# A change to a kernel

A Trainium2 kernel in Tile. Each change is traced through the code before it is run; then its result is given, and at the end why.

## The inputs

From the reference program:

~~~python
D_MODEL = 1024
BATCH = 1
SEQ = 128
DEPTH = 2
DEC_BATCH = 1
DEC_SEQ = 1024
PAST_LEN = 256
GRID_W = 64
RET_H = 4
RET_DK = 64
RET_DV = 64
RET_W = RET_H * RET_DV
DIFF_H = 4
DIFF_DH = 64
DIFF_DV = 2 * DIFF_DH
DIFF_W = DIFF_H * DIFF_DV
HG_H = 4
HG_DK = 64
HG_DV = 64
HG_W = HG_H * HG_DV
MIX_W = RET_W + DIFF_W + HG_W
SPLIT_SIZES = (RET_H * RET_DK, RET_H * RET_DK, RET_W, RET_W,
               DIFF_H * 2 * DIFF_DH, DIFF_H * 2 * DIFF_DH, DIFF_W, DIFF_W,
               HG_H * HG_DK, HG_H * HG_DK, HG_H * HG_DK, HG_W, HG_W)
IN_W = sum(SPLIT_SIZES)
RET_CHUNK = 64
HG_CHUNK = 32
QBLOCK = 128
ROPE_BASE = 10000.0
EPS = 1e-6
kernel_name = 'hybrid_diffusion_parallel_heads_step'
_drawn_inputs = setup_inputs
def setup_inputs(seed: int = 0) -> dict:
    key = jax.random.key(seed)
    ks = jax.random.split(key, 20)
    f32 = jnp.float32
    nrm = lambda k, shape: jax.random.normal(k, shape, f32)
    ret_base = jnp.log(2.0 ** (5.0 + jnp.arange(RET_H, dtype=f32)) - 1.0)
    return {
        'x_prompt': nrm(ks[0], (BATCH, SEQ, D_MODEL)),
        'x_sample': nrm(ks[1], (DEC_BATCH, DEC_SEQ, D_MODEL)),
        'c': nrm(ks[2], (DEC_BATCH, D_MODEL)),
        'c_ctx': nrm(ks[3], (D_MODEL,)),
        'cache_diff_k': nrm(ks[4], (DEC_BATCH, DEPTH, PAST_LEN, DIFF_H, 2, DIFF_DH)),
        'cache_diff_v': nrm(ks[5], (DEC_BATCH, DEPTH, PAST_LEN, DIFF_H, DIFF_DV)),
        'state_ret_fwd': 0.3 * nrm(ks[6], (DEC_BATCH, DEPTH, RET_H, RET_DK, RET_DV)),
        'state_ret_bwd': 0.3 * nrm(ks[7], (DEC_BATCH, DEPTH, RET_H, RET_DK, RET_DV)),
        'state_hgrn_fwd': 0.3 * nrm(ks[8], (DEC_BATCH, DEPTH, HG_H, HG_DK, HG_DV)),
        'state_hgrn_bwd': 0.3 * nrm(ks[9], (DEC_BATCH, DEPTH, HG_H, HG_DK, HG_DV)),
        'norm_g': 1.0 + 0.02 * nrm(ks[10], (DEPTH, D_MODEL)),
        'w_ada': 0.5 * D_MODEL ** -0.5 * nrm(ks[11], (DEPTH, D_MODEL, 3 * D_MODEL)),
        'b_ada': 0.02 * nrm(ks[12], (DEPTH, 3 * D_MODEL)),
        'w_in': D_MODEL ** -0.5 * nrm(ks[13], (DEPTH, D_MODEL, IN_W)),
        'w_out': MIX_W ** -0.5 * nrm(ks[14], (DEPTH, MIX_W, D_MODEL)),
        'ret_decay_logit': ret_base[None, None, :] + 0.1 * nrm(ks[15], (DEPTH, 2, RET_H)),
        'diff_qn_g': 1.0 + 0.02 * nrm(ks[16], (DEPTH, DIFF_DH)),
        'diff_kn_g': 1.0 + 0.02 * nrm(ks[17], (DEPTH, DIFF_DH)),
        'diff_lambda': 0.1 * nrm(ks[18], (DEPTH, 4, DIFF_DH)),
        'hgrn_lb_logit': 1.0 + 0.1 * nrm(ks[19], (DEPTH, HG_W)),
    }
def setup_inputs(seed=0):
    import zlib
    import numpy as np
    out = dict(_drawn_inputs(seed))
    spreads = {}
    factors = {'cache_diff_k': 3.21,
     'cache_diff_v': 2.875,
     'state_ret_fwd': 8.0,
     'state_ret_bwd': 8.0,
     'state_hgrn_fwd': 61.018,
     'state_hgrn_bwd': 56.8,
     'diff_qn_g': 23.644,
     'diff_kn_g': 7.919,
     'diff_lambda': 2.717}
    for name, (base, spread) in spreads.items():
        noise = np.random.default_rng([zlib.crc32(name.encode()), seed]).standard_normal(out[name].shape)
        drawn = base * np.exp(spread * noise) if base else spread * noise
        out[name] = jnp.asarray(drawn.astype(out[name].dtype))
    for name, factor in factors.items():
        out[name] = (out[name] * factor).astype(out[name].dtype)
    return out
~~~

## The kernel

This version passes the check below. Parts that the changes do not touch are left out, as marked.

~~~python
import math
from contextlib import ExitStack, contextmanager
import concourse.bass as bass
import concourse.tile as tile
from concourse import mybir
from concourse._compat import with_exitstack
from concourse.masks import make_identity
F32 = mybir.dt.float32
F32R = mybir.dt.float32r
U8 = mybir.dt.uint8
AF = mybir.ActivationFunctionType
ALU = mybir.AluOpType
AX = mybir.AxisListType
MUL, ADD, SUB, MIN, MAX = ALU.mult, ALU.add, ALU.subtract, ALU.min, ALU.max
P = 128
D = 1024
KT = D // P
NL = 8
NT = NL + 1
CTX = NL
DEPTH = 2
EPS = 1e-6
# ... lines 23 to 35 stand in the diff
    tc: tile.TileContext,
    x_prompt, x_sample, c, c_ctx, cache_diff_k, cache_diff_v,
    state_ret_fwd, state_ret_bwd, state_hgrn_fwd, state_hgrn_bwd,
    norm_g, w_ada, b_ada, w_in, w_out, ret_decay_logit,
    diff_qn_g, diff_kn_g, diff_lambda, hgrn_lb_logit,
    rope_tab, ret_tab, level_mask,
    y_prompt, y_sample, new_cache_k, new_cache_v, new_ret_f, new_ret_b, new_hg_f, new_hg_b,
):
    nc = tc.nc
    pool = lambda name, bufs, space=None: ctx.enter_context(
        tc.tile_pool(name=name, bufs=bufs, **({"space": space} if space else {})))
    const = pool("const", 1)
    lay = pool("lay", 1)
    htp = pool("ht", NG)
    wp = pool("wp", 5)
    rawp = pool("raw", 3)
    evp = pool("ev", 2)
# ... lines 53 to 61 stand in the diff
        with tc.tile_pool(name=name, bufs=1, reuse_waits="tile") as sp:
            scope["pool"] = sp
            yield
            scope.pop("pool")
    def buf(tag, width, bufs):
        return scope["pool"].tile([P, width], F32, tag=tag, name=tag, bufs=bufs)
    def r(ap):
        return ap.bitcast(F32R)
    def small(w, who):
        return smp.tile([P, w], F32, tag=f"{who}{w}", name=f"{who}{w}")
    def psum_t():
        return pst.tile([P, 512], F32, tag="t", name="pt")
    def psum_s():
        return pss.tile([P, 512], F32, tag="s", name="ps_s")
    def bc(ap, shape):
        return ap.broadcast_to(shape)
    def hi_lo(hi, lo, src, eng=None):
        nc.scalar.copy(r(hi), src)
        (eng or nc.gpsimd).tensor_tensor(out=r(lo), in0=src, in1=hi, op=SUB)
    def rstd(ss, w, inv, who):
        v = small(w, who)
        nc.vector.tensor_scalar(out=v, in0=ss, scalar1=inv, scalar2=EPS, op0=MUL, op1=ADD)
        y = small(w, who)
        nc.scalar.activation(out=y, in_=v, func=AF.Ln)
        nc.scalar.activation(out=y, in_=y, func=AF.Exp, scale=-0.5)
# ... lines 87 to 90 left out
        nc.vector.scalar_tensor_tensor(out=o, in0=t, scalar=1.5, in1=y, op0=ADD, op1=MUL)
        return o
    def sigmoid(out, src, tmp=None):
        tmp = out if tmp is None else tmp
        nc.scalar.activation(out=tmp, in_=src, func=AF.Abs)
        nc.scalar.activation(out=tmp, in_=tmp, func=AF.Exp, scale=-1.0)
        nc.scalar.activation(out=tmp, in_=tmp, func=AF.Ln, bias=1.0)
        nc.vector.scalar_tensor_tensor(out=out, in0=src, scalar=0.0, in1=tmp, op0=MIN, op1=SUB)
# ... lines 99 to 103 left out
    ident = const.tile([P, P], F32, name="ident")
    make_identity(nc, ident)
    def as_columns(name, sources):
        n = sum(w for _, w in sources)
        rows = buf("rows", P, 2)
        o = 0
        for src, w in sources:
            nc.sync.dma_start(rows[o:o + w], src)
            o += w
        pt = psum_t()
        nc.tensor.transpose(pt[:, 0:n], rows[0:n, :], ident[0:n, 0:n])
        cols = const.tile([P, n], F32, name=name)
        nc.vector.tensor_copy(cols, pt[:, 0:n])
# ... lines 117 to 123 left out
    cols = as_columns("cols", [(norm_g.rearrange("l (k p) -> (l k) p", p=P), 16),
                               (b_ada.rearrange("l (k p) -> (l k) p", p=P), 48),
                               (hgrn_lb_logit.rearrange("l (k p) -> (l k) p", p=P), 4)])
    gcol = cols[:, 0:16].rearrange("p (l k) -> p l k", l=2)
    bcol = cols[:, 16:64].rearrange("p (l s k) -> p l s k", l=2, s=3)
    lbl = cols[:, 64:68].rearrange("p (l k) -> p l k", l=2)
    A_col, B_col, gate_dram, mods = {}, {}, {}, {}
# ... lines 131 to 138 stand in the diff
            nc.tensor.matmul(pt[:, 2 * j:2 * j + 2], lhsT=rows[0:nr, j * P:(j + 1) * P], rhs=sel[0:nr], start=True, stop=True)
        if l not in mods:
            mods[l] = const.tile([P, 16, 2], F32, name=f"mod{l}")
        nc.vector.tensor_copy(mods[l][:, j0:j0 + n // P].rearrange("p a b -> p (a b)"), pt[:, 0:n // P * 2])
    def ada_finish(l):
        mod = mods[l]
        B = const.tile([P, KT, 2], F32, name=f"B{l}")
        nc.vector.tensor_tensor(out=B, in0=mod[:, 0:8], in1=bc(bcol[:, l, 0].unsqueeze(2), [P, KT, 2]), op=ADD)
        A = const.tile([P, KT, 2], F32, name=f"A{l}")
        nc.vector.tensor_tensor(out=A, in0=mod[:, 8:16], in1=bc(bcol[:, l, 1].unsqueeze(2), [P, KT, 2]), op=ADD)
        nc.vector.scalar_tensor_tensor(out=A, in0=A, scalar=1.0, in1=bc(gcol[:, l].unsqueeze(2), [P, KT, 2]),
                                       op0=ADD, op1=MUL)
        A_col[l], B_col[l] = A, B
    def ada_product(weights):
        n, ws = weights
        ps = psd.tile([P, 512], F32, tag="d", name="pd")
        for kt in range(KT):
# ... lines 156 to 162 stand in the diff
        _, (lw, c0, c1) = blk
        n = c1 - c0
        rows = ada_product(weights)
        if c0 < 2 * D:
            ada_columns(lw, c0 // P, rows, n, 4)
            if c1 == 2 * D:
# ... lines 169 to 178 stand in the diff
    def ada_first():
        H = 512
        for half in range(2):
            banks = [psum_s() for _ in range(2)]
            for kt in range(KT):
                raw = buf("x", D, 11)
                nc.sync.dma_start(raw, w_ada[0, kt * P:(kt + 1) * P, half * D:(half + 1) * D])
                for b, ps in enumerate(banks):
                    w = buf("adhl", 2 * H, 3).rearrange("p (a n) -> p a n", a=2)
                    hi_lo(w[:, 0], w[:, 1], raw[:, b * H:(b + 1) * H], nc.vector)
# ... lines 189 to 191 left out
            for b, ps in enumerate(banks):
                rows = buf("adr", H, 1)
                nc.scalar.copy(rows[0:4], ps[0:4, :])
                ada_columns(0, half * KT + b * H // P, rows, H, 4)
# ... lines 196 to 198 left out
    GATE_BLOCKS = [(0, 3), (3, 6), (6, 8)]
    OUT_BLOCKS = [(0, 384), (384, 768), (768, 1024)]
    def runs(starts):
        out = []
        for i, c0 in enumerate(starts):
            if out and out[-1][1] + out[-1][2] == c0:
                out[-1][2] += P
            else:
                out.append([i * P, c0, P])
        return out
    def block_source(l, blk):
        kind, i = blk
        if kind == "ad":
            lw, c0, c1 = i
            return c1 - c0, lambda kp: [(0, w_ada[lw, kp * 256:(kp + 1) * 256, c0:c1])]
        if kind == "wo":
            c0, c1 = OUT_BLOCKS[i]
            return c1 - c0, lambda kp: [(0, w_out[l, MIX_ROWS[2 * kp]:MIX_ROWS[2 * kp] + 256, c0:c1])]
        w = w_in[l]
        if kind == "gt":
            k0, k1 = GATE_BLOCKS[i]
            rs = runs(GATE_COLS[k0:k1])
            return (k1 - k0) * P, lambda kp: [(o, w[kp * 256:(kp + 1) * 256, c0:c0 + n]) for o, c0, n in rs]
        if kind == "hv":
            return 256, lambda kp: [(0, w[kp * 256:(kp + 1) * 256, 3840:4096])]
        base, step = {"hg": (3072, 256), "at": (1024, 512), "rt": (0, 256)}[kind]
        return 384, lambda kp: [(a * P, w[kp * 256:(kp + 1) * 256, base + a * step + i * P:base + a * step + (i + 1) * P])
                                for a in range(3)]
    def load_weights(l, blk):
        out = []
        n, source = block_source(l, blk)
        for kp in range(4):
            raw = rawp.tile([P, 2, WN], F32, tag="raw", name="raw")
            for o, src in source(kp):
                nc.sync.dma_start(raw[:, :, o:o + src.shape[1]], src.rearrange("(two p) n -> p two n", p=P))
            w = wp.tile([P, 2, 2, WN], F32, tag="w", name="w")
            nc.scalar.copy(r(w[:, 0, :, 0:n]), raw[:, :, 0:n])
            nc.gpsimd.tensor_tensor(out=r(w[:, 1, :, 0:n]), in0=raw[:, :, 0:n], in1=w[:, 0, :, 0:n], op=SUB)
            out.append(w)
        return n, out
    def dense_t(hTg, weights, a):
        n, ws = weights
        ps = psd.tile([P, 512], F32, tag="d", name="pd")
        for kt in range(KT):
            w = ws[kt // 2]
            wh, wl = r(w[:, 0, kt % 2, a * P:(a + 1) * P]), r(w[:, 1, kt % 2, a * P:(a + 1) * P])
            xh, xl = r(hTg[:, kt, 0]), r(hTg[:, kt, 1])
# ... lines 246 to 251 left out
        ps = psd.tile([P, 512], F32, tag="d", name="pd")
# ... lines 253 to 260 left out
    def token_slot(tiles, t):
        g, i = divmod(t, GT)
# ... lines 263 to 265 left out
    def normalise(x):
        sq = buf("nsq", D, 1)
        ss = small(1, "h")
        nc.scalar.activation(out=sq, in_=x, func=AF.Square, accum_out=ss)
        rs = rstd(ss, 1, 1.0 / D, "h")
        nc.vector.tensor_scalar(out=x, in0=x, scalar1=rs[:, 0:1], scalar2=None, op0=MUL)
    def make_hT(l, t, x, hTs):
        cond = 1 if t == CTX else 0
        sq = buf("sq", D, 2)
        hT = token_slot(hTs, t)
        for hf in range(2):
            ps = psum_t()
            for j in range(4):
                kt = 4 * hf + j
                nc.tensor.transpose(ps[:, j * P:(j + 1) * P], x[:, kt * P:(kt + 1) * P], ident)
            for j in range(4):
                kt = 4 * hf + j
                nc.vector.tensor_scalar(out=sq[:, kt * P:(kt + 1) * P], in0=ps[:, j * P:(j + 1) * P],
                                        scalar1=A_col[l][:, kt, cond:cond + 1], scalar2=B_col[l][:, kt, cond:cond + 1],
# ... lines 285 to 291 stand in the diff
        nc.vector.tensor_tensor(out=dst, in0=src, in1=cb, op=MUL)
        t2 = evp.tile([P, n, 64], F32, tag="t2", name="t2")
        xs = src.rearrange("p n (x h i) -> p n x h i", x=2, h=2)
        ts = t2.rearrange("p n (x h i) -> p n x h i", x=2, h=2)
# ... lines 296 to 308 stand in the diff
        nc.scalar.copy(z[:, 256:384], ps[:, 256:384])
# ... lines 310 to 325 stand in the diff
            q = evp.tile([P, 4, 64], F32, tag="zsq", name="zsq")
            nc.vector.tensor_copy(q.rearrange("p a b -> p (a b)"), ps[:, 0:256])
            nc.scalar.copy(z[:, 256:384], ps[:, 256:384])
            rope(z[:, 0:256].rearrange("p (a b) -> p a b", a=4), q, t, nc.gpsimd)
        else:
            nc.scalar.copy(z, ps[:, 0:384])
        spill_out((l, "rt", p), t, z, 384)
    def epilogue_hgrn_v(l, t, ps):
        z = evp.tile([P, 384], F32, tag="z", name="z")
        nc.vector.tensor_copy(z[:, 0:256], ps[:, 0:256])
        spill_out((l, "hv"), t, z[:, 0:256], 256)
    def epilogue_gate(l, i, t, ps):
        k0, k1 = GATE_BLOCKS[i]
        n = (k1 - k0) * P
        z = evp.tile([P, 384], F32, tag="z", name="z")
        sigmoid(z[:, 0:n], ps[:, 0:n])
        nc.vector.tensor_tensor(out=z[:, 0:n], in0=z[:, 0:n], in1=ps[:, 0:n], op=MUL)
        if i == 0:
            gates[t] = dram.tile([P, D], F32, name=f"gt{l}_{t}")
        nc.sync.dma_start(gates[t][:, k0 * P:k1 * P], z[:, 0:n])
    mixed, gates = {}, {}
    def mixed_out(l, t, kt, src):
        if l not in mixed:
            mixed[l] = dram.tile([NT, P, D], F32, name=f"mx{l}")
        nc.sync.dma_start(mixed[l][t:t + src.shape[1], :, kt * P:(kt + 1) * P].rearrange("t p n -> p t n"), src)
    def make_mT(l, t, mTs):
        g, m = buf("mg", D, 2), buf("mm", D, 2)
# ... lines 353 to 355 left out
        for hf in range(2):
            c = slice(hf * 512, (hf + 1) * 512)
            nc.gpsimd.tensor_tensor(out=g[:, c], in0=g[:, c], in1=m[:, c], op=MUL)
            pt = psum_t()
            for j in range(4):
                o = (4 * hf + j) * P
# ... lines 362 to 425 stand in the diff
                                     accum_out=s[:, m:m + 1])
                e.append(em)
            nc.vector.reciprocal(out=r1, in_=s)
            w2 = small(1, "s")
            nc.vector.scalar_tensor_tensor(out=w2, in0=r1[:, 1:2], scalar=s[:, 0:1], in1=nlam, op0=MUL, op1=MUL)
            nc.vector.scalar_tensor_tensor(out=e[0][:, 0:nk], in0=e[1][:, 0:nk], scalar=w2[:, 0:1],
                                           in1=e[0][:, 0:nk], op0=MUL, op1=ADD)
            return e[0]
        def values(tiles, us, r1):
# ... lines 435 to 441 stand in the diff
                pt = psum_t()
                for a, j in enumerate(js):
                    for b, u in enumerate(us):
                        nc.tensor.transpose(pt[:, a * W + b * P:a * W + (b + 1) * P], u[:, j * P:(j + 1) * P], ident)
                m = len(js) * W
                wt = buf("wt", 1024, 2).rearrange("p (a n) -> p a n", a=2)
# ... lines 448 to 469 stand in the diff
            md = ou[:, 256:512].rearrange("p (b n) -> p b n", b=2)
            nc.vector.tensor_tensor(out=md[:, 0:nq], in0=pt[:, 0:W].rearrange("p (b n) -> p b n", b=nq),
                                    in1=bc(y.unsqueeze(2), [P, nq, P]), op=MUL)
            mixed_out(l, tiles[0], 2 + h, md[:, 0:nq])
        order = (CTX, 0, 1, 2, 3, 4, 5, 6, 7)
        qTs = {t: queries(t) for t in order[0:2]}
        pending = None
        for tiles in ((CTX,), (0, 1), (2, 3), (4, 5), (6, 7)):
            r1 = small(4, "r").rearrange("p (b m) -> p b m", m=2)
            us = []
            for b, t in enumerate(tiles):
                us.append(scores(t, qTs.pop(t), r1[:, b]))
                ahead = order.index(t) + 2
                if ahead < NT:
                    qTs[order[ahead]] = queries(order[ahead])
            if pending:
                values(*pending)
            pending = (tiles, us, r1)
        values(*pending)
    def products(dst, K, qview):
        for hh in range(2):
            pr = slice(64 * hh, 64 * hh + 64)
            pt = psum_s()
            for i in range(GT):
                nc.tensor.matmul(pt[:, i * P:(i + 1) * P], lhsT=K[pr, i * P:(i + 1) * P], rhs=qview(pr, i),
                                 start=True, stop=True)
            dst(hh, pt[:, 0:GW])
    def state_updates(g, ktok, v):
        ps = psum_t()
        for d in range(2):
            for i in range(GT):
                for hh in range(2):
                    c = (d * GT + i) * 64
                    o = (g * GT + i) * P + 64 * hh
                    nc.tensor.matmul(ps[64 * hh:64 * hh + 64, c:c + 64], lhsT=ktok(d, i, hh), rhs=v[:, o:o + 64],
                                     start=True, stop=True)
        U = buf("U", GW, 3).rearrange("p (d t n) -> p d t n", d=2, t=GT)
        nc.scalar.copy(U.rearrange("p d t n -> p (d t n)"), ps[:, 0:GW])
        return U
    def recurrence_outputs(l, p, kt, U, dec, QQ, A, v, init, outs):
        S = buf("S", 2 * NL * P, 1).rearrange("p (d t n) -> p d t n", d=2, t=NL)
        nc.gpsimd.memset(S, 0.0)
        for d in range(2):
            for hh in range(2):
                pr = slice(64 * hh, 64 * hh + 64)
                nc.sync.dma_start(S[pr, d, 0 if d == 0 else NL - 1, pr], init[d][0, l, 2 * p + hh])
            nc.sync.dma_start(outs[d][0, l, 2 * p:2 * p + 2].rearrange("h d e -> (h d) e"), U[NG - 1][:, d, GT - 1])
        for step in range(NL - 1):
            for d in range(2):
                t, nt = (step, step + 1) if d == 0 else (NL - 1 - step, NL - 2 - step)
                for hh in range(2):
                    pr = slice(64 * hh, 64 * hh + 64)
                    nc.vector.scalar_tensor_tensor(out=S[pr, d, nt, pr], in0=S[pr, d, t, pr], scalar=dec(d, t)[pr],
                                                   in1=U[t // GT][pr, d, t % GT], op0=MUL, op1=ADD)
        md = buf("md", TW, 1).rearrange("p (t n) -> p t n", t=NT)
        for ts in ((0, 1, 2, 3), (4, 5, 6, 7), (CTX,)):
            ps = psum_s()
            for a, t in enumerate(ts):
                g, i = divmod(t, GT)
                if t < CTX:
                    for d in range(2):
                        nc.tensor.matmul(ps[:, a * P:(a + 1) * P], lhsT=QQ[g][:, 1 - d, i * P:(i + 1) * P], rhs=S[:, d, t],
                                         start=(d == 0), stop=False, skip_group_check=True)
                for hh in range(2):
                    c, o = a * P + 64 * hh, t * P + 64 * hh
                    nc.tensor.matmul(ps[:, c:c + 64], lhsT=A[g][:, hh, i * P:(i + 1) * P], rhs=v[:, o:o + 64],
                                     start=(t == CTX), stop=True, skip_group_check=True)
# ... lines 537 to 540 left out
    def head_norm(dst, ps):
        n = ps.shape[1]
        sq = buf("osq", 512, 1)[:, 0:n * 64].rearrange("p (a b) -> p a b", b=64)
        nc.scalar.activation(out=sq, in_=ps, func=AF.Square)
        ss = small(8, "o")
        nc.vector.tensor_reduce(out=ss[:, 0:n], in_=sq, axis=AX.X, op=ADD)
        y = rstd(ss[:, 0:n], n, 1.0 / 64, "o")
        nc.vector.tensor_tensor(out=dst, in0=ps, in1=bc(y.unsqueeze(2), [P, n, 64]), op=MUL)
    def load_v(key, c0):
        v = buf("v", TW, 1)
        for t in range(NT):
            nc.sync.dma_start(v[:, t * P:(t + 1) * P], spill[key + (t,)][:, c0:c0 + P])
        return v
    def ret_tables(lg, lgc):
        rt = buf("rt", 896, 1)
        nc.sync.dma_start(rt[:, 0:640], ret_tab[:, 0:640])
        rel, up_, lo_ = rt[:, 0:128], rt[:, 128:256], rt[:, 256:384]
# ... lines 558 to 572 left out
    def ret_mixer(l, p, tab, DT, qtab):
# ... lines 574 to 576 left out
        for g in range(NG):
# ... lines 578 to 593 left out
            for d in range(2):
                nc.gpsimd.tensor_tensor(out=Qg[:, 1 - d].rearrange("p (t n) -> p t n", n=P),
                                        in0=qk[:, 0].rearrange("p (t n) -> p t n", n=P),
                                        in1=bc(qtab[:, p, d].unsqueeze(1), [P, GT, P]), op=MUL)
            Ag = buf("A", 2 * GW, 4).rearrange("p (a n) -> p a n", a=2)
            def decayed(hh, pa):
                nc.vector.tensor_tensor(out=Ag[:, hh].rearrange("p (t n) -> p t n", n=P),
                                        in0=pa.rearrange("p (t n) -> p t n", n=P),
                                        in1=bc(DT[:, 2 * p + hh].unsqueeze(1), [P, GT, P]), op=MUL)
            products(decayed, qk[:, 1], lambda pr, i: qk[pr, 0, i * P:(i + 1) * P])
            U.append(state_updates(g, lambda d, i, hh: kt_[:, d, i, 64 * hh:64 * hh + 64], v))
            QQ.append(Qg)
            A.append(Ag)
        recurrence_outputs(l, p, 6 + p, U, lambda d, t: sdec[:, p, d:d + 1], QQ, A, v,
                           (state_ret_fwd, state_ret_bwd), (new_ret_f, new_ret_b))
    def strided(t, off, dims, pr=slice(0, P)):
        a = t[pr]
        return bass.AP(a.tensor, a.offset + off, [list(a.ap[0])] + dims)
    def hgrn_gates(l, p, g, weights):
# ... lines 613 to 618 left out
        ps = dense_t(hT[g], weights, 0)
        with tc.high_priority(HP):
            nc.scalar.mul(q, ps, 0.125)
        if l > 0:
            nc.vector.tensor_scalar(out=F, in0=F, scalar1=oml[:, p:p + 1], scalar2=lb[:, p:p + 1], op0=MUL, op1=ADD)
        KK = buf("KK", 2 * GW, 3).rearrange("p (d n) -> p d n", d=2)
        QQ = buf("QQ", 2 * GW, 4).rearrange("p (d n) -> p d n", d=2)
        nc.vector.tensor_scalar(out=KK, in0=F, scalar1=-1.0, scalar2=1.0, op0=MUL, op1=ADD)
# ... lines 627 to 629 left out
        nc.gpsimd.tensor_tensor(out=Kd, in0=KK[:, 0], in1=KK[:, 1], op=ADD)
        A = buf("A", 2 * GW, 4).rearrange("p (a n) -> p a n", a=2)
        products(lambda hh, pt: nc.scalar.copy(A[:, hh], pt), Kd, lambda pr, i: q[pr, i * P:(i + 1) * P])
        return F, KK, QQ, A
    def hgrn_levels(l, p, g, F, KK, QQ, A):
        tot = F
        for level in range(7):
# ... lines 637 to 640 left out
            nc.scalar.copy(Kc.rearrange("p (n two h) -> p n two h", two=2, h=h), strided(KK, 0, half))
            def masked(hh, pt):
                nc.vector.copy_predicated(out=A[:, hh].rearrange("p (a b) -> p a b", b=P),
                                          mask=bc(lmask[:, level].unsqueeze(1), [P, GT, P]),
                                          data=pt.rearrange("p (a b) -> p a b", b=P))
            products(masked, Kc, lambda pr, i: strided(QQ, i * P, [[2 * h, P // (2 * h)], [GW + h, 2], [1, h]], pr))
            tt = [tot[:, d].rearrange("p (n two) -> p n two", two=2) for d in range(2)]
            for eng, arr, side, idx, d, src in ((nc.vector, QQ, 1, 1, 0, 0), (nc.gpsimd, KK, 0, 0, 0, 1),
                                                (nc.vector, QQ, 0, 0, 1, 1), (nc.gpsimd, KK, 1, 1, 1, 0)):
                a = arr[:, idx].rearrange("p (n two h) -> p n two h", two=2, h=h)[:, :, side]
                eng.tensor_tensor(out=a, in0=a, in1=bc(tt[d][:, :, src].unsqueeze(2), [P, n, h]), op=MUL)
# ... lines 652 to 656 left out
    def hgrn_update(g, KK, v):
        ktok = []
        for d in range(2):
            pt = psum_t()
            for i in range(GT):
                nc.tensor.transpose(pt[:, i * P:(i + 1) * P], KK[:, d, i * P:(i + 1) * P], ident)
            k = buf("ktok", GW, 2)
            nc.scalar.copy(k, pt[:, 0:GW])
# ... lines 665 to 670 stand in the diff
        if g == 0:
            prefetch(l, 1 + p)
# ... lines 673 to 678 stand in the diff
        pair["tot"].append(tot)
        pair["QQ"].append(QQ)
        pair["A"].append(A)
        yield
        if g == NG - 1:
            tots = pair["tot"]
            recurrence_outputs(l, p, p, pair["U"], lambda d, t: tots[t // GT][:, d, t % GT:t % GT + 1], pair["QQ"],
                               pair["A"], pair["v"], (state_hgrn_fwd, state_hgrn_bwd), (new_hg_f, new_hg_b))
    def staggered(units, gap):
        waiting, active, rounds = list(units), [], 0
        while waiting or active:
            if waiting and rounds % gap == 0:
                active.append(waiting.pop(0))
# ... lines 692 to 695 left out
    def hgrn_mixers(l):
        pairs = [{"U": [], "tot": [], "QQ": [], "A": []} for _ in range(2)]
        staggered([hgrn_unit(l, p, g, pairs[p]) for p in range(2) for g in range(NG)], HG_GAP)
    def layer_tables(l):
# ... lines 700 to 702 left out
        nc.sync.dma_start(x, ret_decay_logit[l].rearrange("(o a) b -> o (a b)", o=1).broadcast_to([P, 8]))
        e = lay.tile([P, 8], F32, name="lge")
        nc.scalar.activation(out=e, in_=x, func=AF.Abs)
        nc.scalar.activation(out=e, in_=e, func=AF.Exp, scale=-1.0)
        nc.scalar.activation(out=e, in_=e, func=AF.Ln, bias=1.0)
        lg = lay.tile([P, 8], F32, name="lg")
        nc.vector.scalar_tensor_tensor(out=lg, in0=x, scalar=0.0, in1=e, op0=MIN, op1=SUB)
# ... lines 710 to 719 left out
        nc.scalar.activation(out=sdec, in_=lgc, func=AF.Exp, scale=128.0)
        gq = lay.tile([P, 2, 64], F32, name="gq")
        nc.sync.dma_start(gq[:, 0], diff_qn_g[l:l + 1].broadcast_to([P, 64]))
        nc.sync.dma_start(gq[:, 1], diff_kn_g[l:l + 1].broadcast_to([P, 64]))
        nc.vector.tensor_scalar(out=gq[:, 0], in0=gq[:, 0], scalar1=0.125, scalar2=None, op0=MUL)
        lam_init = 0.8 - 0.6 * math.exp(-0.3 * l)
        lp = evp.tile([P, 384], F32, tag="z", name="lp")[:, 0:256]
        nc.sync.dma_start(lp, diff_lambda[l].rearrange("(o a) b -> o (a b)", o=1).broadcast_to([P, 256]))
        lpv = lp.rearrange("p (a b n) -> p a b n", a=2, b=2)
        pr = evp.tile([P, 2, 64], F32, tag="zsq", name="lpp")
        nc.vector.tensor_tensor(out=pr, in0=lpv[:, :, 0], in1=lpv[:, :, 1], op=MUL)
        s2 = lay.tile([P, 2], F32, name="lam2")
        nc.vector.tensor_reduce(out=s2, in_=pr, axis=AX.X, op=ADD)
        nc.scalar.activation(out=s2, in_=s2, func=AF.Exp)
        nlam = lay.tile([P, 1], F32, name="nlam")
        nc.vector.scalar_tensor_tensor(out=nlam, in0=s2[:, 1:2], scalar=-lam_init, in1=s2[:, 0:1], op0=ADD, op1=SUB)
        return (lg, lgc, kdec, sdec), gq, nlam, lam_init
    x1 = {}
    def x_source(l, t):
        if l == 0:
            return x_prompt[0] if t == CTX else x_sample[0, t * P:(t + 1) * P]
        return x1[t]
# ... lines 742 to 752 stand in the diff
        elif l + 1 < DEPTH:
            nxt.append(load_weights(l + 1, blocks[l + 1][0]))
    ada_first()
    nxt, xs = [], []
    for t in range(NT):
        xt = buf("x", D, 11)
        nc.sync.dma_start(xt, x_source(0, t))
        normalise(xt)
        xs.append(xt)
        if t == 1:
            prefetch(0, -1)
    cs = const.tile([P, NL, 2, 64], F32, name="cs")
    nc.sync.dma_start(cs, rope_tab)
    lmask = const.tile([P, 7, P], U8, name="lmask")
    lmf = buf("x", D, 11)[:, 0:7 * P].rearrange("p (a b) -> p a b", a=7)
# ... lines 768 to 770 left out
    for t in range(NT):
# ... lines 772 to 775 left out
    nc.vector.tensor_tensor(out=lbe, in0=lbl, in1=bc(lbm.unsqueeze(1), [P, 2, 2]), op=SUB)
    nc.scalar.activation(out=lbe, in_=lbe, func=AF.Exp)
    lbs = const.tile([P, 2], F32, name="lbs")
    nc.vector.tensor_tensor(out=lbs, in0=lbe[:, 0], in1=lbe[:, 1], op=ADD)
    nc.vector.reciprocal(out=lbs, in_=lbs)
    nc.vector.tensor_tensor(out=lbe, in0=lbe, in1=bc(lbs.unsqueeze(1), [P, 2, 2]), op=MUL)
    lb = const.tile([P, 2], F32, name="lb")
    nc.vector.tensor_tensor(out=lb, in0=lbe[:, 0], in1=lbe[:, 1], op=ADD)
    nc.vector.tensor_tensor(out=lb, in0=lb, in1=lbe[:, 0], op=SUB)
    oml = const.tile([P, 2], F32, name="oml")
    nc.vector.tensor_scalar(out=oml, in0=lb, scalar1=-1.0, scalar2=1.0, op0=MUL, op1=ADD)
    boot.__exit__(None, None, None)
    scope.clear()
    def project(l, bi, xh=None):
# ... lines 790 to 795 stand in the diff
            return
        if kind == "wo":
# ... lines 798 to 813 stand in the diff
                        epilogue_gate(l, i, t, ps)
            else:
                cond = 1 if t == CTX else 0
                xt = buf("x", D, 3)
                dst = xt[:, c0:c1]
                nc.sync.dma_start(dst, x_source(l, t)[:, c0:c1])
                y = evp.tile([P, 384], F32, tag="z", name="yo")
                nc.vector.tensor_tensor(out=y[:, 0:n], in0=ps[:, 0:n], in1=gv[:, cond], op=MUL)
                nc.vector.tensor_tensor(out=dst, in0=dst, in1=y[:, 0:n], op=ADD)
                if l + 1 < DEPTH:
                    if i == 0:
                        xh[t] = dram.tile([P, D], F32, name=f"x{l}_{t}")
                    nc.sync.dma_start(xh[t][:, c0:c1], dst)
                    if i == 2:
                        nc.sync.dma_start(xt[:, 0:c0], xh[t][:, 0:c0])
                        normalise(xt)
                        make_hT(l + 1, t, xt, hT_next)
                else:
                    o = y_prompt[0] if t == CTX else y_sample[0, t * P:(t + 1) * P]
# ... lines 833 to 838 stand in the diff
            project(l, 0)
            hgrn_mixers(l)
# ... lines 841 to 856 stand in the diff
            for bi in range(len(blocks[l]) - 3, len(blocks[l])):
                project(l, bi, xh)
        x1, hT = xh, hT_next
_INS = ['x_prompt', 'x_sample', 'c', 'c_ctx', 'cache_diff_k', 'cache_diff_v', 'state_ret_fwd', 'state_ret_bwd',
        'state_hgrn_fwd', 'state_hgrn_bwd', 'norm_g', 'w_ada', 'b_ada', 'w_in', 'w_out', 'ret_decay_logit',
# ... lines 862 to 865 left out
def _constants():
# ... lines 867 to 871 left out
    for x, pos in enumerate((t // 64, t % 64)):
# ... lines 873 to 876 left out
    rope = np.ascontiguousarray(tab.reshape(8, 128, 2, 64).transpose(1, 0, 2, 3))
# ... lines 878 to 890 left out
    return {'rope_tab': rope, 'ret_tab': ret, 'level_mask': mask}
def kernel(**inputs):
# ... lines 893 to 901 left out
    for name, a in feed.items():
        arrays[f"in_{name}_dram"] = a
        args.append(nc.dram_tensor(f"in_{name}_dram", a.shape, _mybir.dt.from_np(a.dtype), kind="ExternalInput").ap())
    for i, (shape, dtype) in enumerate(_OUTS):
        dt = _mybir.dt.from_np(_np.dtype(dtype))
        args.append(nc.dram_tensor(f"out_{i}_dram", shape, dt, kind="ExternalOutput").ap())
# ... lines 908 to 911 left out
~~~

## The check

Each version is built for the chip and then run in the instruction-level simulator with its race detector on. The run must end, and the outputs must be finite and agree with the reference within bounds. A version can fail by a data race, a semaphore race, a deadlock, NaN or inf, wrong values, a read of memory that it has not written, or a refusal by the build. The simulator fills memory that was never written with NaN and refuses most reads of bytes that still belong to an earlier tile. Tile gives a tile its slot at its first write; tiles of one tag take their slots in the order in which the code first writes them, while other ready work may be reordered; a deadlock over slots is found when the kernel is built.

## Change 1, to the kernel above

~~~diff
--- before.py
+++ after.py
@@ -23,13 +23,17 @@
 WN = 384
 HP = 100000
 NKEY = 1280
-NJ = NKEY // P
+NKT = NT + 2
+EB = 4
 TW = NT * P
 QTB = 3
 HG_GAP = 5
+KLATE = 1
 GT = 3
 NG = NT // GT
 GW = GT * P
+def phase(nc, name):
+    pass
 @with_exitstack
 def backbone_kernel(
     ctx: ExitStack,
@@ -53,9 +57,9 @@
     smp = pool("sm", 8)
     scope = {}
     psd = pool("psd", 2, bass.MemoryType.PSUM)
-    pss = pool("pss", 4, bass.MemoryType.PSUM)
+    pss = pool("pss", 3, bass.MemoryType.PSUM)
     pst = pool("pst", 2, bass.MemoryType.PSUM)
-    pso = None
+    psk = pool("psk", 1, bass.MemoryType.PSUM)
     dram = pool("dram", 1, bass.MemoryType.DRAM)
     @contextmanager
     def scratch(name):
@@ -131,8 +135,8 @@
     sc4 = const.tile([P, KT, 4], F32, name="sc4")
     hi_lo(sc4[:, :, 0:2], sc4[:, :, 2:4], scT, nc.vector)
     sel = const.tile([P, 2], F32, name="sel")
-    nc.vector.tensor_copy(sel[0:4], ident[0:4, 0:2])
-    nc.vector.tensor_tensor(out=sel[0:4], in0=sel[0:4], in1=ident[0:4, 2:4], op=ADD)
+    nc.vector.memset(sel[0:5], 1.0)
+    nc.vector.tensor_tensor(out=sel[0:4], in0=ident[0:4, 0:2], in1=ident[0:4, 2:4], op=ADD)
     def ada_columns(l, j0, rows, n, nr):
         pt = psd.tile([P, 512], F32, tag="d", name="pd")
         for j in range(n // P):
@@ -156,7 +160,7 @@
             for a in range(2):
                 nc.tensor.matmul(ps[0:4, 0:n], lhsT=r(sc4[:, kt]), rhs=r(ws[kt // 2][:, a, kt % 2, 0:n]),
                                  start=(kt == 0 and a == 0), stop=(kt == KT - 1 and a == 1))
-        rows = evp.tile([P, 384], F32, tag="ad", name="ad", bufs=1)
+        rows = buf("ad", 384, 1)
         nc.scalar.copy(rows[0:4, 0:n], ps[0:4, 0:n])
         return rows
     def epilogue_ada(l, blk, weights):
@@ -169,10 +173,10 @@
                 ada_finish(lw)
             return
         pt = psd.tile([P, 512], F32, tag="d", name="pd")
-        nc.tensor.matmul(pt[0:2, 0:n], lhsT=sel[0:4], rhs=rows[0:4, 0:n], start=True, stop=True)
-        g = evp.tile([P, 384], F32, tag="adg", name="adg", bufs=1)[0:2, 0:n]
-        nc.sync.dma_start(g, b_ada[lw:lw + 1, c0:c1].broadcast_to([2, n]))
-        nc.vector.tensor_tensor(out=g, in0=pt[0:2, 0:n], in1=g, op=ADD)
+        nc.sync.dma_start(rows[4:5, 0:n], b_ada[lw:lw + 1, c0:c1])
+        nc.tensor.matmul(pt[0:2, 0:n], lhsT=sel[0:5], rhs=rows[0:5, 0:n], start=True, stop=True)
+        g = rows[0:2, 0:n]
+        nc.vector.tensor_copy(g, pt[0:2, 0:n])
         if lw not in gate_dram:
             gate_dram[lw] = dram.tile([2, D], F32, name=f"gd{lw}")
         nc.sync.dma_start(gate_dram[lw][:, c0 - 2 * D:c1 - 2 * D], g)
@@ -285,7 +289,7 @@
                                         op0=MUL, op1=ADD)
             s = sq[:, hf * 512:(hf + 1) * 512].rearrange("p (k n) -> p k n", n=P)
             hi_lo(hT[:, 4 * hf:4 * hf + 4, 0], hT[:, 4 * hf:4 * hf + 4, 1], s)
-    def rope(dst, src, t, eng):
+    def rope_parts(dst, src, t, eng):
         n = src.shape[1]
         cb = bc(cs[:, t, 0].unsqueeze(1), [P, n, 64])
         sv = cs[:, t, 1].rearrange("p (x h i) -> p x h i", x=2, h=2)
@@ -296,13 +300,16 @@
         for hh in range(2):
             eng.tensor_tensor(out=ts[:, :, :, hh, :], in0=xs[:, :, :, 1 - hh, :],
                               in1=bc(sv[:, :, hh, :].unsqueeze(1), [P, n, 2, 16]), op=MUL)
+        return t2
+    def rope(dst, src, t, eng):
+        t2 = rope_parts(dst, src, t, eng)
         eng.tensor_tensor(out=dst, in0=dst, in1=t2, op=ADD)
     spill = {}
     def spill_out(key, t, src, w):
         d = dram.tile([P, w], F32, name=f"sp_{'_'.join(map(str, key))}_{t}")
         nc.sync.dma_start(d, src)
         spill[key + (t,)] = d
-    def epilogue_attn(l, h, t, ps, gq):
+    def epilogue_attn(l, h, t, ps, gq, kd):
         z = evp.tile([P, 384], F32, tag="z", name="z")
         sq = evp.tile([P, 4, 64], F32, tag="zsq", name="zsq")
         nc.scalar.activation(out=sq.rearrange("p a b -> p (a b)"), in_=ps[:, 0:256], func=AF.Square)
@@ -310,16 +317,25 @@
         ss = small(4, "e")
         nc.vector.tensor_reduce(out=ss, in_=sq, axis=AX.X, op=ADD)
         rs = rstd(ss, 4, 1.0 / 64, "e")
-        dst = sq if t < CTX else z[:, 0:256].rearrange("p (a b) -> p a b", a=4)
+        zv = z[:, 0:256].rearrange("p (a b) -> p a b", a=4)
+        dst = sq if t < CTX else zv
         for g in range(4):
             nc.vector.scalar_tensor_tensor(out=dst[:, g], in0=ps[:, g * 64:(g + 1) * 64], scalar=rs[:, g:g + 1],
                                            in1=gq[:, g // 2], op0=MUL, op1=MUL)
+        kd4 = kd.rearrange("p (m u d) -> p m u d", m=2, u=2)
+        twice = lambda ap: bc(ap.unsqueeze(2), [P, 2, 2, 64])
         if t < CTX:
-            rope(z[:, 0:256].rearrange("p (a b) -> p a b", a=4), sq, t, nc.gpsimd)
+            t2 = rope_parts(zv, sq, t, nc.gpsimd)
+            nc.gpsimd.tensor_tensor(out=kd4, in0=twice(zv[:, 2:4]), in1=twice(t2[:, 2:4]), op=ADD)
+            nc.gpsimd.tensor_tensor(out=zv[:, 0:2], in0=zv[:, 0:2], in1=t2[:, 0:2], op=ADD)
         else:
+            nc.gpsimd.tensor_copy(kd4, twice(zv[:, 2:4]))
             nc.sync.dma_start(new_cache_k[0, l, :, h].rearrange("p c d -> p (c d)"), z[:, 128:256])
             nc.sync.dma_start(new_cache_v[0, l, :, h], z[:, 256:384])
-        spill_out((l, "at", h), t, z, 384)
+        spill_out((l, "atq", h), t, z[:, 0:128], 128)
+        if t == 0:
+            spill[l, "atv", h] = dram.tile([NT, P, P], F32, name=f"sp_v{l}_{h}")
+        nc.sync.dma_start(spill[l, "atv", h][t], z[:, 256:384])
     def epilogue_ret(l, p, t, ps):
         z = evp.tile([P, 384], F32, tag="z", name="z")
         if t < CTX:
@@ -362,64 +378,60 @@
                 nc.tensor.transpose(pt[:, j * P:(j + 1) * P], g[:, o:o + P], ident)
             hi_lo(mT[:, 4 * hf:4 * hf + 4, 0], mT[:, 4 * hf:4 * hf + 4, 1],
                   pt.rearrange("p (k n) -> p k n", n=P), nc.vector)
-    def attn_mixer(l, h, nlam, lam_init):
-        kst = [buf("kst", NKEY, 2) for _ in range(2)]
-        vh, vl = [buf("vhl", NKEY, 2) for _ in range(2)]
-        cu = buf("kvc", 512, 1)
-        kc = cu[:, 0:256].rearrange("p (a n) -> p a n", a=2)
-        vc = cu[:, 256:512].rearrange("p (a n) -> p a n", a=2)
-        for j in range(NJ + 1):
-            ku = buf("kv", 512, 3)
-            kv = ku[:, 0:256]
-            if j < NL or j == NJ:
-                nc.sync.dma_start(kv, spill[(l, "at", h, j if j < NL else CTX)][:, 128:384])
+    def transposed_keys(kst, j, n, kd):
+        pt = psk.tile([P, 512], F32, tag="k", name="pk")
+        for a in range(n):
+            for m in range(2):
+                o = (m * n + a) * P
+                nc.tensor.transpose(pt[:, o:o + P], kd[:, (2 * a + m) * P:(2 * a + m + 1) * P], ident)
+        dst, p2 = kst[:, :, j * P:(j + n) * P], pt[:, 0:2 * n * P].rearrange("p (m n) -> p m n", m=2)
+        nc.scalar.copy(r(dst), p2)
+        nc.vector.tensor_tensor(out=r(dst[64:128]), in0=p2[64:128], in1=dst[64:128], op=SUB)
+    def attn_keys(l, h):
+        kst = buf("kst", 2 * NKT * P, 2).rearrange("p (m n) -> p m n", m=2)
+        kd = buf("kd", 512, 2)
+        for j in range(2):
+            for u in range(2):
+                nc.sync.dma_start(kd.rearrange("p (j m u d) -> p j m u d", j=2, m=2, u=2)[:, j, :, u],
+                                  cache_diff_k[0, l, j * P:(j + 1) * P, h])
+        transposed_keys(kst, NT, 2, kd)
+        return kst
+    def attn_mixer(l, h, kst, nlam, lam_init):
+        vh, vl = [buf("vhl", NKT * P, 2) for _ in range(2)]
+        for j0 in range(0, NKT, GT):
+            n = min(GT, NKT - j0)
+            vs = buf("vs", GT * P, 2)[:, 0:n * P]
+            if j0 < NT:
+                src = spill[l, "atv", h][j0:j0 + n].rearrange("t p n -> p t n")
             else:
-                rr = slice((j - NL) * P, (j - NL + 1) * P)
-                nc.sync.dma_start(kv[:, 0:128], cache_diff_k[0, l, rr, h].rearrange("p c d -> p (c d)"))
-                nc.sync.dma_start(kv[:, 128:256], cache_diff_v[0, l, rr, h])
-            khl = ku[:, 256:512].rearrange("p (c a d) -> p c a d", c=2, a=2)
-            hi_lo(khl[:, :, 0, :], khl[:, :, 1, :], kv[:, 0:128].rearrange("p (c d) -> p c d", c=2))
+                src = cache_diff_v[0, l, :, h].rearrange("(t p) n -> p t n", p=P)
+            nc.sync.dma_start(vs.rearrange("p (t n) -> p t n", n=P), src)
+            c = slice(j0 * P, (j0 + n) * P)
+            hi_lo(vh[:, c], vl[:, c], vs)
+        def queries(i):
+            qd = buf("qd", 256, 2)
+            src = spill[l, "atq", h, i].rearrange("p (m d) -> p m d", m=2)
+            for u in range(2):
+                nc.sync.dma_start(qd.rearrange("p (m u d) -> p m u d", m=2, u=2)[:, :, u], src)
             pt = psum_t()
             for m in range(2):
-                nc.tensor.transpose(pt[:, m * P:(m + 1) * P], khl[:, m].rearrange("p a d -> p (a d)"), ident)
-            for m in range(2):
-                dst = kst[m][:, j * P:(j + 1) * P] if j < NJ else kc[:, m]
-                nc.scalar.copy(r(dst), pt[:, m * P:(m + 1) * P])
-            if j < NJ:
-                hi_lo(vh[:, j * P:(j + 1) * P], vl[:, j * P:(j + 1) * P], kv[:, 128:256])
-            else:
-                hi_lo(vc[:, 0], vc[:, 1], kv[:, 128:256])
-        def queries(i):
-            qu = buf("qu", 640, 2)
-            qr = qu[:, 512:640]
-            nc.sync.dma_start(qr, spill[(l, "at", h, i)][:, 0:128])
-            qd = qu[:, 0:512].rearrange("p (c a u d) -> p c a u d", c=2, a=2, u=2)
-            for m in range(2):
-                qb = bc(qr[:, 64 * m:64 * m + 64].unsqueeze(1), [P, 2, 64])
-                hi_lo(qd[:, m, 0], qd[:, m, 1], qb)
-            pt = psum_t()
-            for m in range(2):
-                for a in range(2):
-                    o = (2 * m + a) * P
-                    nc.tensor.transpose(pt[:, o:o + P], qd[:, m, a].rearrange("p u d -> p (u d)"), ident)
-            qv = buf("qT", 512, QTB)
-            qT = qv.rearrange("p (m a n) -> p m a n", m=2, a=2)
-            nc.scalar.copy(r(qv), pt)
+                nc.tensor.transpose(pt[:, m * P:(m + 1) * P], qd[:, m * P:(m + 1) * P], ident)
+            qT = buf("qT", 512, QTB).rearrange("p (m a n) -> p m a n", m=2, a=2)
+            hi_lo(qT[:, :, 0], qT[:, :, 1], pt[:, 0:256].rearrange("p (m n) -> p m n", m=2), nc.vector)
             return qT
         def scores(i, qT, r1):
             nk = NKEY if i < CTX else P
             e, s = [], small(2, "s")
-            chunks = [(k0, min(nk, k0 + 512)) for k0 in range(0, nk, 512)]
+            chunks = ((0, 0, 512), (512, 512, 512), (1024, NT * P, 256)) if i < CTX else ((0, CTX * P, P),)
             for m in range(2):
-                keys = kst[m] if i < CTX else kc[:, m]
                 mx = small(4, "s")
-                em = buf("e", NKEY, 5)
-                for x, (k0, k1) in enumerate(chunks):
+                em = buf("e", NKEY, EB)
+                for x, (o, k0, n) in enumerate(chunks):
                     S = psum_s()
                     for a in range(2):
-                        nc.tensor.matmul(S[:, 0:k1 - k0], lhsT=r(qT[:, m, a]), rhs=r(keys[:, k0:k1]),
+                        nc.tensor.matmul(S[:, 0:n], lhsT=r(qT[:, m, a]), rhs=r(kst[:, m, k0:k0 + n]),
                                          start=(a == 0), stop=(a == 1))
-                    nc.vector.tensor_scalar(out=em[:, k0:k1], in0=S[:, 0:k1 - k0], scalar1=1.0, scalar2=None,
+                    nc.vector.tensor_scalar(out=em[:, o:o + n], in0=S[:, 0:n], scalar1=1.0, scalar2=None,
                                             op0=MUL, op1=MAX, accum_out=mx[:, x:x + 1])
                 nc.vector.tensor_reduce(out=mx[:, 3:4], in_=mx[:, 0:len(chunks)], axis=AX.X, op=MAX, negate=True)
                 nc.scalar.activation(out=em[:, 0:nk], in_=em[:, 0:nk], func=AF.Exp, bias=mx[:, 3:4],
@@ -435,7 +447,8 @@
             nq = len(tiles)
             W = nq * P
             latent = tiles[0] < CTX
-            nj = NJ if latent else 1
+            tks = [j for j in range(NKT) if j != CTX] if latent else [CTX]
+            nj = len(tks)
             po = psum_s()
             for j0 in range(0, nj, 2):
                 js = list(range(j0, min(nj, j0 + 2)))
@@ -448,22 +461,20 @@
                 nc.scalar.copy(r(wt[:, 0, 0:m]), pt[:, 0:m])
                 nc.vector.tensor_tensor(out=r(wt[:, 1, 0:m]), in0=pt[:, 0:m], in1=wt[:, 0, 0:m], op=SUB)
                 for a, j in enumerate(js):
-                    Vh = vh[:, j * P:(j + 1) * P] if latent else vc[:, 0]
-                    Vl = vl[:, j * P:(j + 1) * P] if latent else vc[:, 1]
+                    Vh, Vl = (v[:, tks[j] * P:(tks[j] + 1) * P] for v in (vh, vl))
                     wh, wl = r(wt[:, 0, a * W:(a + 1) * W]), r(wt[:, 1, a * W:(a + 1) * W])
                     nc.tensor.matmul(po[:, 0:W], lhsT=r(Vh), rhs=wh, start=(j == 0), stop=False)
                     nc.tensor.matmul(po[:, 0:W], lhsT=r(Vh), rhs=wl, start=False, stop=False)
                     nc.tensor.matmul(po[:, 0:W], lhsT=r(Vl), rhs=wh, start=False, stop=(j == nj - 1))
-            ou = buf("ou", 640, 1)
+            ou = buf("ou", 512, 1)
             oT = ou[:, 0:256]
             nc.scalar.copy(oT[:, 0:W], po[:, 0:W])
             pt = psum_t()
             for b in range(nq):
                 nc.tensor.transpose(pt[:, b * P:(b + 1) * P], oT[:, b * P:(b + 1) * P], ident)
-            junk = ou[:, 512:640]
             ss = small(2, "v")
             for b in range(nq):
-                nc.scalar.activation(out=junk, in_=pt[:, b * P:(b + 1) * P], func=AF.Square, scale=r1[:, b, 0:1],
+                nc.scalar.activation(out=oT[:, b * P:(b + 1) * P], in_=pt[:, b * P:(b + 1) * P], func=AF.Square, scale=r1[:, b, 0:1],
                                      accum_out=ss[:, b:b + 1])
             y = rstd(ss[:, 0:nq], nq, 1.0 / P, "v")
             nc.vector.scalar_tensor_tensor(out=y, in0=y, scalar=1.0 - lam_init, in1=r1[:, 0:nq, 0], op0=MUL, op1=MUL)
@@ -665,6 +676,7 @@
             ktok.append(k)
         return state_updates(g, lambda d, i, hh: ktok[d][:, i * P + 64 * hh:i * P + 64 * hh + 64], v)
     def hgrn_unit(l, p, g, pair):
+        phase(nc, f"{l}Dhg{p}")
         if g == 0:
             pair["w"] = nxt.pop()
         F, KK, QQ, A = hgrn_gates(l, p, g, pair["w"])
@@ -673,6 +685,7 @@
         yield
         for tot in hgrn_levels(l, p, g, F, KK, QQ, A):
             yield
+            phase(nc, f"{l}Mhg{p}")
         if g == 0:
             pair["v"] = load_v((l, "hv"), p * P)
         pair["U"].append(hgrn_update(g, KK, pair["v"]))
@@ -742,11 +755,11 @@
     ada_cuts = (0, 384, 768, 1152, 1536, 1792, 2 * D)
     blocks = {}
     for l in range(DEPTH):
-        blocks[l] = [("hv", 0), ("hg", 0), ("hg", 1), ("rt", 0), ("rt", 1), ("at", 0), ("at", 1), ("at", 2), ("at", 3)]
+        blocks[l] = [("hv", 0), ("hg", 0), ("hg", 1), ("rt", 0), ("rt", 1), ("gt", 0)] + [("at", h) for h in range(4)]
         blocks[l] += [("ad", (l, 2 * D + c0, 2 * D + c1)) for c0, c1 in OUT_BLOCKS]
         if l + 1 < DEPTH:
             blocks[l] += [("ad", (l + 1, c0, c1)) for c0, c1 in zip(ada_cuts, ada_cuts[1:])]
-        blocks[l] += [("gt", 0), ("gt", 1), ("gt", 2), ("wo", 0), ("wo", 1), ("wo", 2)]
+        blocks[l] += [("gt", 1), ("gt", 2), ("wo", 0), ("wo", 1), ("wo", 2)]
     def prefetch(l, bi):
         if bi + 1 < len(blocks[l]):
             nxt.append(load_weights(l, blocks[l][bi + 1]))
@@ -790,6 +803,7 @@
         kind, i = blocks[l][bi]
         weights = nxt.pop()
         n = weights[0]
+        phase(nc, f"{l}D{kind}{i if kind != 'ad' else ''}")
         if kind == "ad":
             epilogue_ada(l, blocks[l][bi], weights)
             prefetch(l, bi)
@@ -798,16 +812,21 @@
             c0, c1 = OUT_BLOCKS[i]
             gv = buf("gv", 2 * WN, 2)[:, 0:2 * n].rearrange("p (c n) -> p c n", c=2)
             nc.sync.dma_start(gv, gate_dram[l][:, c0:c1].unsqueeze(0).broadcast_to([P, 2, n]))
+        if kind == "at":
+            kst, late = attn_keys(l, i), []
         for t in range(NT):
             if (kind, i) == ("wo", 0):
                 make_mT(l, t, hT)
             ps = dense(hT[t // GT][:, :, :, t % GT * P:(t % GT + 1) * P], weights)
+            if kind == "at" and t % 2 == 0:
+                kd = buf("kd", 512, 2)
+                late.append((t, min(2, NT - t), kd))
             if kind != "wo":
                 with tc.high_priority(HP):
                     if kind == "hv":
                         epilogue_hgrn_v(l, t, ps)
                     elif kind == "at":
-                        epilogue_attn(l, i, t, ps, gq)
+                        epilogue_attn(l, i, t, ps, gq, kd[:, t % 2 * 256:t % 2 * 256 + 256])
                     elif kind == "rt":
                         epilogue_ret(l, i, t, ps)
                     else:
@@ -833,6 +852,10 @@
                     nc.sync.dma_start(o[:, c0:c1], dst)
             if t == 0:
                 prefetch(l, bi)
+            while kind == "at" and late and t >= min(CTX, late[0][0] + 1 + KLATE):
+                transposed_keys(kst, *late.pop(0))
+        if kind == "at":
+            return kst
     for l in range(DEPTH):
         tab, gq, nlam, lam_init = layer_tables(l)
         with scratch("hgrn"):
@@ -841,16 +864,23 @@
             project(l, 3)
         with scratch("ret"):
             DT, qtab = ret_tables(tab[0], tab[1])
+            phase(nc, f"{l}Mrt0")
             ret_mixer(l, 0, tab, DT, qtab)
             project(l, 4)
+            phase(nc, f"{l}Mrt1")
             ret_mixer(l, 1, tab, DT, qtab)
             project(l, 5)
         with scratch("attn"):
+            kst = project(l, 6)
             for h in range(4):
-                attn_mixer(l, h, nlam, lam_init)
+                phase(nc, f"{l}Mat{h}")
+                kn = kst
                 if h < 3:
-                    project(l, 6 + h)
-            for bi in range(9, len(blocks[l]) - 3):
+                    attn_mixer(l, h, kn, nlam, lam_init)
+                    kst = project(l, 7 + h)
+                else:
+                    attn_mixer(l, h, kn, nlam, lam_init)
+            for bi in range(10, len(blocks[l]) - 3):
                 project(l, bi)
         xh, hT_next = {}, {}
         with scratch("out"):
~~~

### Trace

1. Hunks in order.
- Constants: `NKT = 11`, `EB = 4`, `KLATE = 1`, `NJ` removed; `phase` is empty.
- PSUM pools: `pss` 4 to 3, new `psk` with 1 buffer.
- `sel`: memset of rows 0:5, then rows 0:4 overwritten.
- `ada_product`: `rows` comes from scope tag `ad`.
- `epilogue_ada`: bias DMA into `rows[4:5]`, matmul over 5 rows, `g` aliases `rows[0:2]`.
- `rope_parts` split out, returns `t2`.
- `epilogue_attn`: writes `kd`, spills `atq` and `atv`.
- `transposed_keys`, `attn_keys`, `attn_mixer`: tags `kst`, `kd`, `vhl`, `vs`, `qd`, `qT`, `e`; new chunks.
- `values`: `tks`, `ou` 512 wide, Square output into `oT`.
- `blocks`: `("gt", 0)` moved to index 5.
- `project`: `late` queue, returns `kst`; layer loop reindexed.

2. PSUM count: 2 + 3 + 2 + 1 = 8 banks of 8. Is `pss` at 3 short? `values` holds `po` through its loop, which otherwise takes only `psum_t`; each `S` in `scores` is freed by its `tensor_scalar`; `ada_first` holds two and its `ada_columns` uses `psd`; `products` holds one at a time. No slot cycle appears.

3. Adaptive gate. `sel` rows 0..3 become [1,0], [0,1], [1,0], [0,1], equal to the old copy-plus-add; row 4 stays [1,1], so the matmul adds the bias to both conditions. `rows[0:4]` is written by ScalarE, `rows[4:5]` by the DMA, both before `rhs=rows[0:5, 0:n]`. The copy into `rows[0:2]` depends on `pt`, hence follows the matmul's read. The `ad` blocks are indices 10..18 (layer 0) and 10..12 (layer 1); `range(10, len - 3)` is 10..20 and 10..14, indented inside `scratch("attn")`, so `scope["pool"]` exists.

4. Block order. `project(l, 5)` is now `gt 0`, inside `ret`; its epilogue uses `evp` and `dram` only and creates `gates[t]` ahead of `gt 1`. Indices 6..9 are `at 0..3`, reached by `project(l, 6)` and `7 + h`. Each `prefetch(l, bi)` loads `bi + 1`, so `nxt.pop()` stays matched.

5. `epilogue_attn`. `z` holds q at 0:128, k at 128:256, v at 256:384. For `t < CTX`, `rope_parts` writes `zv = sq * cos` on VectorE and `t2` on GpSimd. `kd4[m, u] = zv[2+m] + t2[2+m]`, and `zv[0:2]` gets its sum before the `atq` spill of `z[:, 0:128]`. Unsummed `zv[2:4]` is no longer spilled. GpSimd operands are all SBUF, three free dims, each partition reading only itself. `atv` is created at `t == 0`, the first trip, and all nine slices are written before `attn_mixer`.

6. `kd` slots, two buffers. Write order per head: cache tile C, then kd0 (t=0,1), kd2, kd4, kd6, kd8. Pop rule `t >= min(8, t0 + 2)`:
- t=0: kd0 takes the second slot.
- t=2: kd2 needs C's slot, freed by the transposes in `attn_keys`; kd0 popped at the end.
- t=4: kd4 needs kd0's slot, whose reader was traced at t=2; kd2 popped.
- t=6: kd4 popped after kd6 takes kd2's slot.
- t=8: kd8 takes kd4's slot; kd6 and kd8 both popped, since 8 ≥ 8.
Each release precedes its waiter in trace order. For kd8, `n = min(2, 1) = 1`: the reads are `(2a+m)*P` = 0:256, exactly the half written at `t % 2 == 0`.

7. `transposed_keys`. Column block `2a+m` of `kd` is token tile a, map m, laid out (u d), in both the epilogue and the cache load. It lands at `o = (m*n + a)*P`: for n=2 offsets 0, 128, 256, 384; for n=1 offsets 0, 128. `p2` splits by m with width `n*P`, matching `dst`. Coverage of `kst`, 1408 columns per m: j = 0, 2, 4, 6 give 0:1024, j=8 gives 1024:1152, j=9 gives 1152:1408. Partitions 0:64 and 64:128 both hold kᵀ; the copy writes the float32r form on all 128, then 64:128 become `p2 - hi`, the low part. That is the old (hi; lo) layout, made by the operations of `hi_lo`. The subtraction has one PSUM input, all operands start at partition 64, and it reads `dst`, so it follows the ScalarE access to the bank. With one `psk` buffer the next transposes wait on that subtraction, traced earlier.

8. The cache DMA: destination `[:, j, :, u]` is [128, 2, 64], source `cache_diff_k[0, l, rows, h]` is [128, 2, 64]; four DMAs cover 512 disjoint columns. `kst` has two slots: head h+1 writes the other one, head h+2 waits on mixer h, which is already traced.

9. Values. `j0` = 0, 3, 6 load three `atv` tiles each; `j0 = 9` has n=2 and reads the cache, 256 rows as (t p). `vh` and `vl` are covered over 0:1408. Latent `tks` = 0..7, 9, 10, ten entries; `u` column block j=8 (1024:1152) pairs with V tile 9. In `scores` the chunk `(1024, 1152, 256)` puts cache keys at `em` 1024:1280, so block 8 is key tile 9 and block 9 is tile 10. Context uses `(0, 1024, 128)` and `tks = [8]`. `start` at j=0 and `stop` at j=9 are unchanged in meaning.

10. Queries. `qd` is (m u d), both u written; the transposes give qᵀ duplicated on both partition halves. `hi_lo` with `nc.vector` keeps GpSimd off PSUM and reads `hi` after ScalarE writes it. The two matmuls sum (qh + ql)·(kh + kl), as before.

11. Is `EB = 4` a deadlock? `scores` keeps e0 until `values` and frees e1 inside itself. Slots: CTX takes two and frees one. Tile 0: held CTX.e0, plus two, peak 3. Tile 1: held CTX.e0 and 0.e0, plus two, peak 4; then `values(CTX)` frees one. Tile 2: held 0.e0, 1.e0, plus two, peak 4, then three held. Tile 3: e0 takes the fourth; e1 needs a fifth. It frees when `values((0,1))` transposes `us`, which is traced after `scores(3)`.

12. Does that release depend on tile 3's e1? `values((0,1))` needs `us`, its own `r1`, `vh`, `vl`, `psum_t`, `wt` and `po = psum_s()`. `po` shares tag `s` with every `S`, and tiles of one tag are first written in code order, so `po` is written only after the three `S` tiles of tile 3, m=1. Those three take all 3 `pss` slots, and each is released only by `tensor_scalar(out=em[:, o:o + n], in0=S...)`, the write waiting for an `e` slot. So `po` gets no bank.

13. Can `us` be released without `po`? The loop has five trips, `j0` = 0..8, and the last reads of `u` are at `j0 = 8`. `wt` has 2 slots, freed by matmuls into `po`; trips 0 and 2 fill them. Trips 4 and 6 transpose into the two `pst` banks and stall on `wt`. Trip 8 has no bank, so 0.e0 and 1.e0 stay held; 2.e0 and 3.e0 wait on later `values`. The cycle is e slot, `values` transposes, `pst`, `wt`, `po`, `pss` slot, e slot. The old count of 5 equals the peak found in step 11.

14. The Square into `oT` follows the transposes through `pt`; `md` uses 256:512, a separate range. Attention scope growth is a few KiB from `kst` and `vhl`, offset by one fewer `e` and smaller `qd`; the total over all pools cannot be formed from the printed lines.

15. The data paths of steps 3 to 10 close. The slot cycle of steps 11 to 13 holds on every schedule, first at layer 0, head 0, tile 3, and a slot deadlock is found at build. A space refusal is only possible and unsupported by a sum. The build is expected to report a deadlock.

Verdict before the run: it deadlocks (chance of passing: 6 in 100).

### Result

The version deadlocked.

~~~text
DeadlockException: Deadlock detected!
Tile gq_12598 (needed by I-12599, InstDMACopy from kernel.py::735) is waiting for a slot of tag 'gq' (without tag= or offset=, a tile's tag is its name) of pool 'lay' (bufs=1); all of that tag's slots are held by gq_777.
Tile vhl_6529 (needed by I-6533, InstTensorCopy from kernel.py::83) is waiting for a slot of tag 'vhl' (without tag= or offset=, a tile's tag is its name) of pool 'attn' (bufs=2); all of that tag's slots are held by vhl_5149, vhl_5150.
Tile wt_5464 (needed by I-5465, InstTensorCopy from kernel.py::461) is waiting for a slot of tag 'wt' (without tag= or offset=, a tile's tag is its name) of pool 'attn' (bufs=2); all of that tag's slots are held by wt_5436, wt_5450.
Tile ps_s_5430 (needed by I-5439, InstMatmult from kernel.py::466) is waiting for a slot of tag 's' of pool 'pss' (bufs=3); all of that tag's slots are held by ps_s_5403, ps_s_5407, ps_s_5411.
Tile e_5402 (needed by I-5406, InstTensorScalarPtr from kernel.py::434) is waiting for a slot of tag 'e' (without tag= or offset=, a tile's tag is its name) of pool 'attn' (bufs=4); all of that tag's slots are held by e_5219, e_5265, e_5340, e_5386.
Tile pt_5487 (needed by I-5488, InstMatmult from kernel.py::458) is waiting for a slot of tag 't' of pool 'pst' (bufs=2); all of that tag's slots are held by pt_5459, pt_5473.
Tile vs_6539 (needed by I-6540, InstDMACopy from kernel.py::408) is waiting for a slot of tag 'vs' (without tag= or offset=, a tile's tag is its name) of pool 'attn' (bufs=2); all of that tag's slots are held by vs_6531, vs_6535.
Tile w_7426 (needed by I-7427, InstTensorCopy from kernel.py::239) is waiting for a slot of tag 'w' (without tag= or offset=, a tile's tag is its name) of pool 'wp' (bufs=5); all of that tag's slots are held by w_6039, w_6046, w_6053, w_6060, w_7419.
[cut]
~~~

## Trying a fix

Steps 11 to 13 already found this fault. `e_5402` is tile 3's second map; `e` is full, the three `pss` holders keep `ps_s_5430`, the accumulator `po`, out, and `wt_5464` and `pt_5487` stall behind it. A repair must put `values` ahead of tile 3's scores.

~~~diff
--- before.py
+++ after.py
@@ -494,6 +494,6 @@
                 if ahead < NT:
                     qTs[order[ahead]] = queries(order[ahead])
-            if pending:
-                values(*pending)
+                if b == 0 and pending:
+                    values(*pending)
             pending = (tiles, us, r1)
         values(*pending)
~~~

At tile 2 the slots hold 0.e0, 1.e0 and tile 2's two tiles: exactly four. The values of tiles 0 and 1 now take `po` before any `S` of tile 3, so they finish and free two slots; tile 3 then needs three. Later trips repeat this count. No slot is added, so space stays as it was; raising `EB` would add 5 KiB. The remaining risk is a space refusal or a data fault that the deadlock hid. Chance of passing: 86 in 100.

The patched version passed the check.

The run confirms that consuming the pending pair after the first tile of the next pair ends the deadlock with `EB = 4`; the patched version was not run on a chip. This cures the fault for the check. In the code's order the deferred `values` still follows the first tile's scores of the next pair, but now comes before the second tile's. "A repair must put `values` ahead of tile 3's scores" is too strong: a fifth `e` slot, if it fits, would also break the cycle.

## Why change 1 failed

The rule is stated under the check: a tile gets its slot at its first write, tiles of one tag are first written in code order, and a slot cycle is reported at build. Before the change the order of `scores` and `values` was the same, but `buf("e", NKEY, 5)` covered the peak of five, and `pss` had a fourth bank, which left one for `po` beside three `S` tiles.

On a chip. The build stops while the instructions are being ordered, so no program exists and nothing reaches a chip.

The trace in hindsight. Steps 11 to 13 decided it, and they hold. Step 2 is false in "No slot cycle appears": `pss` is in the cycle, as step 12 then found. The total over all pools could not be formed from the printed lines; the patched version adds no buffer and passes, so the space of this change fits. Step 14's "a few KiB from `kst` and `vhl`" is low: the printed widths grow those two tags by 13 KiB per partition before the offsets. The patch leaves the paths of steps 3 to 10 as they were, and the passing run bears out their outcome as a whole, though it tested none of them alone.

To carry over. When a change lowers the buffer count of a tag whose tiles are held across a deferred consumer, count the live tiles at the worst trip, then check whether that consumer needs a slot of a tag whose earlier-written tiles wait on the blocked write.
